# A change to a kernel

A Trainium2 kernel in raw Bass. Each change is traced through the code before it is run; then its result is given, and at the end why.

## The inputs

From the reference program:

~~~python
D_MODEL = 1024
BATCH = 1
SEQ = 1024
DEPTH = 1
MLA_HEADS = 8
QK_NOPE = 64
QK_ROPE = 32
V_HEAD = 64
Q_LORA = 256
KV_LORA = 128
ROPE_THETA = 10000.0
Q_BLOCK = 128
MLA_WIDTH = MLA_HEADS * V_HEAD
RWKV_HEADS = 8
RWKV_HEAD = 64
RWKV_WIDTH = RWKV_HEADS * RWKV_HEAD
DECAY_LORA = 64
A_LORA = 64
GATE_LORA = 128
GN_EPS = 64e-5
N_BRANCHES = 2
MIX_WIDTH = MLA_WIDTH + RWKV_WIDTH
FFN_HIDDEN = 2816
CONV_WIDTH = 3
NORM_EPS = 1e-6
MLA_COLS = Q_LORA + KV_LORA + QK_ROPE
RWKV_COLS = 3 * RWKV_WIDTH + A_LORA + 2 * DECAY_LORA + 2 * GATE_LORA
GATE_COLS = N_BRANCHES * D_MODEL
IN_COLS = MLA_COLS + RWKV_COLS + GATE_COLS
N_MIXERS = 4
D_FF = 4 * D_MODEL
RMS_EPS = 1e-6
CONV_KERNEL = 31
SHORT_CONV = 3
FOX_HEADS = 16
FOX_HEAD_DIM = D_MODEL // FOX_HEADS
GLA_HEADS = 4
GLA_DK = D_MODEL // 2
GLA_DV = D_MODEL
GLA_DK_HEAD = GLA_DK // GLA_HEADS
GLA_DV_HEAD = GLA_DV // GLA_HEADS
GLA_GATE_RANK = 16
GLA_TAU = 16.0
GLA_CHUNK = 64
_drawn_inputs = setup_inputs
def setup_inputs(seed=0):
    out = dict(first_inputs(seed))
    for name, value in second_inputs(seed + 1).items():
        if name != "x":
            out[name + "_2"] = value
    return out
def setup_inputs(seed=0):
    import zlib
    import numpy as np
    out = dict(_drawn_inputs(seed))
    spreads = {}
    factors = {'b_gate': 3.178,
     'q_a_norm_g': 8.0,
     'kv_a_norm_g': 8.0,
     'qn_norm_g': 8.0,
     'qr_norm_g': 8.0,
     'kn_norm_g': 8.0,
     'kr_norm_g': 8.0,
     'w2': 64.0,
     'a0': 14.144,
     'ln_x_b': 30.069,
     'ffn_conv_b': 19.98,
     'a_b_in_2': 67.212,
     'a_conv_b_2': 59.531,
     'a_ln_b_2': 86.914,
     'a_b_out_2': 60.801,
     'a2': 3.703,
     'k_k': 24.317,
     'k_a': 8.0,
     'r_k': 4.833,
     'ln_x_g': 8.0,
     'norm_ffn_g': 5.502,
     'mix_norm_2': 26.4,
     'mlp_norm_2': 3.738,
     'a_ln_g_2': 32.294}
    for name, (base, spread) in spreads.items():
        noise = np.random.default_rng([zlib.crc32(name.encode()), seed]).standard_normal(out[name].shape)
        drawn = base * np.exp(spread * noise) if base else spread * noise
        out[name] = __import__('jax').numpy.asarray(drawn.astype(out[name].dtype))
    for name, factor in factors.items():
        out[name] = (out[name] * factor).astype(out[name].dtype)
    return out
~~~

## The kernel

This version passes the check below. Parts that the changes do not touch are left out, as marked.

~~~python
import math
import numpy as np
import concourse.bass as bass
from concourse import mybir
F32 = mybir.dt.float32
F32R = mybir.dt.float32r
I32 = mybir.dt.int32
OP = mybir.AluOpType
AF = mybir.ActivationFunctionType
AX = mybir.AxisListType.X
S = 1024
KB = 1024
KAPPA = math.exp(-0.5)
VC = {}
def _vcols():
    at = 0
    for name, n in (("norm_mix_g", 8), ("b_gate", 16), ("mu_p", 16), ("mu_n", 16), ("qn_g", 1), ("kn_g", 1),
                    ("q_a_g", 2), ("kv_a_g", 1), ("norm_ffn_g", 8), ("conv_w", 66), ("conv_b", 22),
                    ("mix_norm", 8), ("mlp_norm", 8), ("a_b_in", 16), ("a_conv_w", 248), ("a_conv_b", 8),
                    ("a_ln_g", 8), ("a_ln_b", 8), ("a_b_out", 8)):
        VC[name] = at
        at += n
    return at
NV = _vcols()
ROWS = ["a0", "w0f", "w0b", "k_k", "k_a", "r_k", "ln_g", "ln_b"]
CC = {}
def _ccols():
    at = 0
    for name, n in (("ident", 128), ("ones", 128), ("id64", 64), ("ones2", 2), ("tri", 4 * 128), ("smask", 2 * 256),
                    ("lmask", 4 * 64), ("bm", 64), ("id16", 16), ("bd", 128), ("invf", 16), ("mhalf", 24), ("qscale", 1)):
        CC[name] = at
        at += n
    return at
NC_ = _ccols()
def constants():
# ... lines 36 to 40 left out
    c[:, CC["id64"]:CC["id64"] + 64] = np.tile(np.eye(64), (2, 1))
# ... lines 42 to 67 left out
PANELS = (["mla0", "mla1"] + [f"rw{i}" for i in range(8)] + [f"gt{i}" for i in range(8)] + ["uq", "ukv"]
# ... lines 69 to 72 left out
PIX = {n: i for i, n in enumerate(PANELS)}
CUT = 700
NPE = 5
TILES = (0, 7, 1, 6, 2, 5, 3, 4)
ATT = 0.50
class Engine:
    def __init__(self, sem):
        self.sem, self.n, self.ops, self.seen = sem, 0, [], {}
    def wait(self, *toks):
        for t in toks:
            if t is None:
                continue
            if isinstance(t, list):
                self.wait(*t)
                continue
            sem, val = t
            if self.seen.get(sem.name, 0) < val:
                self.seen[sem.name] = val
                self.ops.append(lambda e, sem=sem, val=val: e.wait_ge(sem, val))
    def do(self, fn, sig=True):
        if not sig:
            self.ops.append(fn)
            return None
        self.n += 1
        self.ops.append(lambda e: fn(e).then_inc(self.sem, 1))
        return (self.sem, self.n)
    def tt(self, out, a, b, op, sig=True):
        return self.do(lambda e: e.tensor_tensor(out, a, b, op), sig)
    def ts(self, out, a, s1, s2, op0, op1=None, sig=True):
        if op1 is None:
            return self.do(lambda e: e.tensor_scalar(out, a, s1, None, op0), sig)
        return self.do(lambda e: e.tensor_scalar(out, a, s1, s2, op0, op1), sig)
    def stt(self, out, a, s, b, op0, op1, sig=True):
        return self.do(lambda e: e.scalar_tensor_tensor(out=out, in0=a, scalar=s, in1=b, op0=op0, op1=op1), sig)
    def copy(self, out, a, sig=True):
        return self.do(lambda e: e.tensor_copy(out, a), sig)
    def red(self, out, a, op, sig=True, negate=False):
        return self.do(lambda e: e.tensor_reduce(out, a, AX, op, negate=negate), sig)
    def recip(self, out, a, sig=True):
        return self.do(lambda e: e.reciprocal(out, a), sig)
    def memset(self, out, v, sig=True):
        return self.do(lambda e: e.memset(out, v), sig)
    def act(self, out, a, f, scale=1.0, bias=0.0, accum=None, sig=True):
        if accum is None:
            return self.do(lambda e: e.activation(out, a, f, bias=bias, scale=scale), sig)
        return self.do(lambda e: e.activation(out, a, f, bias=bias, scale=scale, accum_out=accum), sig)
    def mm(self, out, lhsT, rhs, start, stop, sig=False, free=False):
        return self.do(lambda e: e.matmul(out, lhsT, rhs, start=start, stop=stop, skip_group_check=free), sig)
    def tr(self, out, a, ident, sig=False):
        return self.do(lambda e: e.transpose(out, a, ident), sig)
class Dma:
    def __init__(self, eng, sems):
        self.eng, self.sems, self.k, self.last = eng, sems, 0, {}
    def go(self, out, in_):
        i = self.k % len(self.sems)
        n = self.k // len(self.sems) + 1
        self.k += 1
        sem = self.sems[i]
        if n > 1:
            self.eng.wait((sem, 16 * (n - 1)))
        self.eng.ops.append(lambda e: e.dma_start(out, in_).then_inc(sem, 16))
        self.last[i] = (sem, 16 * n)
        return (sem, 16 * n)
class Banks:
    def __init__(self, aps):
        self.aps, self.free, self.k = aps, [[] for _ in aps], 0
    def take(self, pe):
        i = self.k % len(self.aps)
        self.k += 1
        pe.wait(*self.free[i])
        return i, self.aps[i]
    def done(self, i, *toks):
        self.free[i] = list(toks)
def build(nc, A, out, dbg=None):
    base = -(-nc.sbuf_base // 64) * 64
    def sb(name, kb, shape, dt=F32):
        return nc.alloc_sbuf_tensor_at(name, shape, dt, offset=base + int(kb * 1024))
    T = Engine(nc.alloc_semaphore("s_pe"))
    V = Engine(nc.alloc_semaphore("s_dve"))
    C = Engine(nc.alloc_semaphore("s_act"))
    G = Engine(nc.alloc_semaphore("s_pool"))
    P = Engine(nc.alloc_semaphore("s_sp"))
    ld = Dma(P, [nc.alloc_semaphore(f"s_ld{i}") for i in range(16)])
    st = Dma(G, [nc.alloc_semaphore(f"s_st{i}") for i in range(8)])
    ps = nc.alloc_psum_tensor("ps", [128, 4096], F32)
    bank = [ps[:, 512 * i:512 * (i + 1)] for i in range(8)]
    cc = sb("cc", 195, [128, NC_])
    vc = sb("vc", 195 + 9, [128, NV])
    t_cc = ld.go(cc[:, :], A["consts"])
    t_vc = ld.go(vc[:, :], A["vecs"])
    def K(name, n, o=0):
        return cc[:, CC[name] + o:CC[name] + o + n]
    def vec(name, i=0, p0=0, p1=128):
        return vc[p0:p1, VC[name] + i:VC[name] + i + 1]
    ident, ones = K("ident", 128), K("ones", 128)
    raw = [sb(f"raw{i}", 8 * i, [128, 2048]) for i in range(3)]
    whi = [sb(f"whi{i}", 24 + 16 * i, [128, 2048], F32R) for i in range(2)]
    wlo = [sb(f"wlo{i}", 32 + 16 * i, [128, 2048], F32R) for i in range(2)]
    NP = len(PANELS)
    p_ld, p_sp, p_pe = [None] * NP, [None] * NP, [None] * NP
    state = {"ld": 0, "sp": 0, "end": PIX["wo0"]}
    def load_panels(upto):
        while state["ld"] < min(upto, state["end"]):
            i = state["ld"]
            if i >= 3:
                P.wait(p_sp[i - 3])
            p_ld[i] = ld.go(raw[i % 3][:, :], A["panels"][i])
            state["ld"] += 1
    def split_panels(upto, after=()):
        while state["sp"] < min(upto, state["end"]):
            i = state["sp"]
            load_panels(i + 1)
            C.wait(p_ld[i], p_pe[i - 2] if i >= 2 else None, *after)
            hi = C.act(whi[i % 2][:, :], raw[i % 3][:, :], AF.Copy)
            V.wait(p_ld[i], hi)
            lo = V.tt(wlo[i % 2][:, :], raw[i % 3][:, :], whi[i % 2][:, :].bitcast(F32), OP.subtract)
            p_sp[i] = [hi, lo]
            state["sp"] += 1
            load_panels(i + 3)
    def panel(i):
        split_panels(i + 1)
        T.wait(p_sp[i])
        return whi[i % 2], wlo[i % 2]
    def panel_done(i, tok):
        p_pe[i] = tok
        split_panels(i + 3)
    Hhi = sb("Hhi", 56, [128, 8, S], F32R)
    Hlo = sb("Hlo", 88, [128, 8, S], F32R)
    xT = sb("xT", 120, [128, 8, S])
    ring = Banks(bank)
    def hs(h):
        return slice(512 * h, 512 * (h + 1))
    def cm(w, wcols, mov, kcs, sig=True):
        n0, n1 = wcols
        M = n1 - n0
        b = [ring.take(T) for _ in range(2)]
        for x, kc in enumerate(kcs):
            wk = kc if not isinstance(kc, tuple) else kc[0]
            mk = kc if not isinstance(kc, tuple) else kc[1]
            for q, (wi, mi) in enumerate(((0, 0), (0, 1), (1, 0))):
                for h in range(2):
                    last = x == len(kcs) - 1 and q == 2
                    tok = T.mm(b[h][1][0:M, :], w[wi][:, wk, n0:n1], mov[mi][:, mk, 512 * h:512 * (h + 1)],
                               start=(x == 0 and q == 0), stop=last, sig=last)
                    if last:
                        b[h] = (b[h][0], b[h][1], tok)
        return b
    def split(src, hi, lo, toks_in, toks_free, eng):
        C.wait(toks_in, toks_free)
        a = C.act(hi, src, AF.Copy)
        eng.wait(toks_in, toks_free, a)
        b = eng.tt(lo, src, hi.bitcast(F32), OP.subtract)
        return [a, b]
    def cms(outs, mov, t_mov):
        bs = [[ring.take(T) for _ in range(2)] for _ in outs]
        for kc in range(8):
            T.wait(t_mov[kc])
            for x, (w, (n0, n1)) in enumerate(outs):
                for q, (wi, mi) in enumerate(((0, 0), (0, 1), (1, 0))):
                    for h in range(2):
                        last = kc == 7 and q == 2
                        tok = T.mm(bs[x][h][1][0:n1 - n0, :], w[wi][:, kc, n0:n1],
                                   mov[mi][:, kc, 512 * h:512 * (h + 1)], start=kc == 0 and q == 0, stop=last, sig=last)
                        if last:
                            bs[x][h] = (bs[x][h][0], bs[x][h][1], tok)
        return bs
    def rms(gname, tmp, rs, t_x, t_h, t_rs=None):
        b = [ring.take(T) for _ in range(2)]
        out_t, t_mm = [], [None, None]
        for kc in range(8):
            t = tmp[kc % 2]
            C.wait(t_x[kc], t_mm[kc % 2], t_vc)
            a = C.act(t, xT[:, kc, :], AF.Square)
            T.wait(a, t_cc)
            for h in range(2):
                t_mm[kc % 2] = T.mm(b[h][1], ones, t[:, 512 * h:512 * (h + 1)], kc == 0, kc == 7, sig=h == 1)
            C.wait(t_h)
            a = C.act(Hhi[:, kc, :], xT[:, kc, :], AF.Copy, scale=vec(gname, kc))
            V.wait(t_x[kc], t_vc, t_h, a)
            v = V.stt(Hlo[:, kc, :], xT[:, kc, :], vec(gname, kc), Hhi[:, kc, :].bitcast(F32), OP.mult, OP.subtract)
            out_t.append([a, v])
        V.wait(t_mm[1], t_rs)
        for h in range(2):
            v = V.ts(rs[:, 512 * h:512 * (h + 1)], b[h][1], 1.0 / KB, 1e-6, OP.mult, OP.add)
            ring.done(b[h][0], v)
        C.wait(v)
        a = C.act(rs, rs, AF.Sqrt)
        V.wait(a)
        return out_t, V.recip(rs, rs)
    scr = {}
    def dram(name, shape):
        scr[name] = nc.dram_tensor(name, shape, F32, kind="Internal").ap()
        return scr[name]
    stores = []
    t_x = [ld.go(xT[:, kc, :], A["xT"][:, kc, :]) for kc in range(8)]
    load_panels(3)
    tmp = [sb(f"tmp{i}", 152 + 4 * i, [128, S])[:, :] for i in range(2)]
    rs = sb("rs", 160, [128, S])[:, :]
    mlac = sb("mlac", 164, [128, 8, 416])
    ub = [sb(f"ub{i}", 177.5 + 4.25 * i, [128, S + 2]) for i in range(2)]
    so = [sb(f"so{i}", 186.25 + 4 * i, [128, S]) for i in range(2)]
    c0 = sb("c0", 194.5, [128, 16])
    V.wait(t_vc)
    v = V.tt(c0[:, :], vc[:, VC["mu_p"]:VC["mu_p"] + 16], vc[:, VC["mu_n"]:VC["mu_n"] + 16], OP.add)
    V.wait(v)
    t_c0 = V.ts(c0[:, :], c0[:, :], -1.0, 1.0, OP.mult, OP.add)
    t_pad = []
    for i in range(2):
        V.memset(ub[i][:, 0:1], 0.0)
        t_pad.append(V.memset(ub[i][:, S + 1:S + 2], 0.0))
    t_H, t_rs = rms("norm_mix_g", tmp, rs, t_x, [])
    rst = sb("rst", 194.625, [128, 8])
    V.wait(t_rs, t_H)
    v = V.tt(tmp[0].rearrange("p (j t) -> p j t", j=8), rs.rearrange("p (j t) -> p j t", j=8),
             ident[:, None, :].broadcast_to([128, 8, 128]), OP.mult)
    V.wait(v)
    t_rst = V.red(rst[:, :], tmp[0].rearrange("p (j t) -> p j t", j=8), OP.add)
    t_mlac = [[None, None] for _ in range(8)]
    for i in range(2):
        whi_, wlo_ = panel(PIX[f"mla{i}"])
        W = [x[:, 0:8 * 208].rearrange("p (k n) -> p k n", k=8) for x in (whi_, wlo_)]
        bs, toks = [None] * 8, [None] * 8
        for js in (range(6), range(6, 8)):
            for j in js:
                bs[j] = ring.take(T)
            for kc in range(8):
                T.wait(t_H[kc])
                for j in js:
                    for q, (mi, wi) in enumerate(((0, 0), (0, 1), (1, 0))):
                        tok = T.mm(bs[j][1][:, 0:208], (Hhi, Hlo)[mi][:, kc, 128 * j:128 * (j + 1)], W[wi][:, kc, :],
                                   kc == 0 and q == 0, kc == 7 and q == 2, sig=kc == 7 and q == 2)
                    toks[j] = tok
        for j in range(8):
            C.wait(toks[j], t_rst)
            a = C.act(mlac[:, j, 208 * i:208 * (i + 1)], bs[j][1][:, 0:208], AF.Copy, scale=rst[:, j:j + 1])
            t_mlac[j][i] = a
            ring.done(bs[j][0], a)
        panel_done(PIX[f"mla{i}"], tok)
    rwt = dram("rwt", [16, 128, S])
    RW = [(i // 2, 128 * (i % 2), 128) for i in range(12)] + [(6, 0, 128), (6, 128, 64), (7, 0, 128), (7, 128, 128)]
    t_so = [None, None]
    t_ub = [None, None]
    t_rw = []
    for ch in range(16):
        pi, n0, M = RW[ch]
        i = PIX[f"rw{pi}"]
        whi_, wlo_ = panel(i)
        nn = 192 if pi == 6 else 256
        W = [x[:, 0:8 * nn].rearrange("p (k n) -> p k n", k=8) for x in (whi_, wlo_)]
        b = cm(W, (n0, n0 + M), (Hhi, Hlo), range(8))
        if n0 == 128:
            panel_done(i, b[1][2])
        u, o = ub[ch % 2], so[ch % 2]
        V.wait(t_ub[ch % 2], t_pad[ch % 2], t_rs, b[0][2])
        a = V.tt(u[0:M, 1:513], b[0][1][0:M, :], rs[0:M, 0:512], OP.mult)
        ring.done(b[0][0], a)
        V.wait(b[1][2])
        a = V.tt(u[0:M, 513:1025], b[1][1][0:M, :], rs[0:M, 512:1024], OP.mult)
        ring.done(b[1][0], a)
        V.wait(a, t_so[ch % 2], t_c0, t_pad[ch % 2])
        v = V.ts(o[0:M, :], u[0:M, 1:S + 1], c0[0:M, ch:ch + 1], None, OP.mult)
        V.wait(v)
        v = V.stt(o[0:M, :], u[0:M, 0:S], vec("mu_p", ch, 0, M), o[0:M, :], OP.mult, OP.add)
# ... lines 336 to 355 left out
    qgs = sb("qgs", 157, [128, 1])
    P.wait(t_H, t_rst)
    t_pos = ld.go(pos[:, :], A["pos"])
    t_rg = ld.go(rg[:, :, :], A["rgain"][None, :, :].broadcast_to([128, 2, 32]))
    cs = sb("cs", 152, [128, 2, 8, 16])
    ang = sb("ang", 153, [128, 128])[:, :]
    kk_ = sb("kk_", 153.5, [128, 128])[:, :]
    rr = sb("rr", 154, [128, 128])[:, :]
    posf = sb("posf", 154.5, [128, 8])[:, :]
    V.wait(t_pos, t_H, t_rst, v)
    v = V.copy(posf, pos[:, :])
    V.wait(v, t_cc)
    v = V.tt(ang.rearrange("p (j f) -> p j f", j=8), posf[:, :, None].broadcast_to([128, 8, 16]),
             K("invf", 16)[:, None, :].broadcast_to([128, 8, 16]), OP.mult)
    MAGIC = 12582912.0
    V.wait(v)
    v = V.ts(kk_, ang, 1.0 / (2 * math.pi), MAGIC, OP.mult, OP.add)
    V.wait(v)
    v = V.ts(kk_, kk_, -MAGIC, None, OP.add)
    c1 = 6.28125
    c2 = 2 * math.pi - c1
# ... lines 377 to 384 left out
    V.wait(v)
    v = V.ts(ang, rr, math.pi / 2, -2 * math.pi, OP.is_gt, OP.mult)
    V.wait(v)
    v = V.tt(ang, ang, rr, OP.add)
    V.wait(v)
    v = V.ts(ang, ang, math.pi / 2, lim, OP.add, OP.min)
    V.wait(v)
    v = V.ts(ang, ang, -lim, None, OP.max)
    v2 = V.ts(rr, rr, lim, -lim, OP.min, OP.max)
    C.wait(v, v2)
    a = C.act(cs[:, 0, :, :].rearrange("p j f -> p (j f)"), ang, AF.Sin)
    t_cs = C.act(cs[:, 1, :, :].rearrange("p j f -> p (j f)"), rr, AF.Sin)
    V.wait(t_vc)
    t_qgs = V.tt(qgs[:, :], vec("qn_g"), K("qscale", 1), OP.mult)
    ss = sm[:, 0:24].rearrange("p (j n) -> p j n", j=8)
    rsd = sm[:, 32:56].rearrange("p (j n) -> p j n", j=8)
    t_ss = []
    for j in range(8):
        C.wait(t_mlac[j], t_ub)
        for n, (o, w) in enumerate(((0, 256), (256, 128), (384, 32))):
            a = C.act(sq[:, o + 416 * (j % 2):o + 416 * (j % 2) + w], mlac[:, j, o:o + w], AF.Square,
                      accum=ss[:, j, n:n + 1])
        C.wait(t_ss[-1] if t_ss else None)
        t_ss.append(a)
    V.wait(a)
    for n, w in enumerate((256, 128, 32)):
        v = V.ts(ss[:, :, n:n + 1], ss[:, :, n:n + 1], 1.0 / w, 1e-6, OP.mult, OP.add)
    G.wait(v, t_cc)
    g = G.tt(sm[:, 32:56], sm[:, 0:24], K("mhalf", 24), OP.pow)
    V.wait(g)
    for j in range(8):
        for n, (o, w) in enumerate(((0, 256), (256, 128), (384, 32))):
            v = V.ts(mlac[:, j, o:o + w], mlac[:, j, o:o + w], rsd[:, j, n:n + 1], None, OP.mult)
    def rope(out, src, n, j, t_in, scratch, gain, eng):
        x = scratch[:, 0:32 * n].rearrange("p (n c) -> p n c", n=n)
        m1 = scratch[:, 32 * n:64 * n].rearrange("p (n c) -> p n c", n=n)
        m2 = scratch[:, 64 * n:96 * n].rearrange("p (n c) -> p n c", n=n)
        cb = cs[:, 0, j:j + 1, :].broadcast_to([128, n, 16])
        sb_ = cs[:, 1, j:j + 1, :].broadcast_to([128, n, 16])
        eng.wait(t_in, t_rg, t_cs)
        a_ = eng.tt(x, src, rg[:, gain:gain + 1, :].broadcast_to([128, n, 32]), OP.mult)
# ... lines 426 to 438 left out
    for ch in range(16):
        i = PIX[f"gt{ch // 2}"]
        whi_, wlo_ = panel(i)
        W = [x[:, :].rearrange("p (k n) -> p k n", k=8) for x in (whi_, wlo_)]
# ... lines 443 to 458 left out
    if dbg and dbg[0] == "p1":
        P.wait(t_rw, t_gt, [x for y in t_mlac for x in y])
        P.wait(ld.go(dbg[1]["mlac"], mlac[:, :, :]))
        for c in range(16):
            m = 64 if c == 13 else 128
# ... lines 464 to 469 left out
    QN = sb("QN", 80, [128, 3, 8, 96])
    KN = sb("KN", 89, [128, 3, 8, 96])
    Vs = sb("Vs", 128, [128, 4, 512])
    QTs = [sb(f"QTs{i}", 136 + 8 * i, [96, 2, 8, 128]) for i in range(2)]
    QS = [sb(f"QS{i}", (186, 16)[i], [128, 768]) for i in range(2)]
    KS = [sb(f"KS{i}", (189, 19)[i], [128, 1024]) for i in range(2)]
# ... lines 476 to 478 left out
    for h in range(2):
        for n in range(3):
            gcol = vec("q_a_g", n) if n < 2 else vec("kv_a_g")
            b, ap = ring.take(T)
            for q in range(4):
                tok = T.tr(ap[:, 128 * q:128 * (q + 1)], mlac[:, 4 * h + q, 128 * n:128 * (n + 1)], ident,
                           sig=q == 3)
            C.wait(tok, t_vc, t_Hread)
            hi = cThi[:, n, 512 * h:512 * (h + 1)]
            V.wait(tok)
# ... lines 489 to 502 left out
    def load_a(n):
        if n >= 8:
            return
        j = TILES[n]
        tj = slice(128 * j, 128 * (j + 1))
        P.wait(t_cmr[n - 2] if n >= 2 else None)
        t_cm[n] = ld.go(cmt[n % 2][:, :, :], rwt[0:12, :, tj].rearrange("c p t -> p c t"))
        t_lo[n] = [ld.go(lot[n % 2][:, 0, :], rwt[12, :, tj]), ld.go(lot[n % 2][0:64, 1, :], rwt[13, 0:64, tj]),
                   ld.go(lot[n % 2][:, 2:4, :], rwt[14:16, :, tj].rearrange("c p t -> p c t"))]
# ... lines 512 to 531 left out
        done = []
# ... lines 533 to 546 left out
    def heads_in(j):
# ... lines 548 to 550 left out
        for kc in range(2):
# ... lines 552 to 560 left out
        QS_, KS_ = QS[j % 2], KS[j % 2]
# ... lines 562 to 617 left out
    def fence(stores=True):
        toks = [(E.sem, E.n) for E in (T, V, C, G)] + list(ld.last.values())
        if stores:
            toks += list(st.last.values())
        for E in (T, V, C, G, P):
            E.wait(*toks)
    fence()
    ring.free = [[] for _ in range(8)]
    NF = 10
    rwf = dram("rwf", [8, 128, NF * 512])
    F = [sb(f"F{i}", 20 * i, [128, NF, 512]) for i in range(2)]
    wa = [sb(f"wa{i}", 56 + 16 * i, [128, 8, 512]) for i in range(2)]
    sma = sb("sma", 88, [128, 64])
    def row(name):
        return rows[:, ROWS.index(name), :]
    def heads(x):
        return x.rearrange("p (h c) -> p h c", h=8)
    def over(x, n=64):
        return x[:, :, None].broadcast_to([128, 8, n])
# ... lines 637 to 727 left out
    ring = Banks(bank[0:4])
# ... lines 729 to 764 left out
    D = [Dir(0, 42, 76, 84, 92), Dir(1, 93.75, 154, 186, 162)]
    HH = [(e, p) for e in range(2) for p in range(4)]
    def load_b(d, step):
        if step >= 8:
            return
        x, j = D[d], (step if d == 0 else 7 - step)
        o = L2[d][step % 2]
        P.wait(x.done[step - 2] if step >= 2 else None, t_Fst[j])
        x.tL2[step] = [ld.go(o[:, 0:2, :].rearrange("p f c -> p (f c)"), rwf[j][:, 4 * 512:6 * 512]),
                       ld.go(o[:, 2, :], rwf[j][:, (7 + 2 * d) * 512:(8 + 2 * d) * 512])]
        o = L1[d]
        P.wait(x.rd.get("L1"))
        x.tL[step] = [ld.go(o[:, 0:4, :].rearrange("p f c -> p (f c)"), rwf[j][:, 0:4 * 512]),
                      ld.go(o[:, 4, :], rwf[j][:, (6 + 2 * d) * 512:(7 + 2 * d) * 512])]
# ... lines 779 to 783 left out
    def cols(n):
        return slice(64 * n, 64 * (n + 1))
    def group(d, step):
# ... lines 787 to 830 left out
        for n, (src, tk) in enumerate(((x.At, tA), (x.Bt, tB), (x.Rt, tR), (x.Kt, tK))):
# ... lines 832 to 835 left out
            E = C if n % 2 == 0 else V
# ... lines 837 to 919 left out
        def part(ap, lev, s):
            b_ = 1 << lev
            if len(ap.shape) == 2:
                return ap.rearrange("p (g s b) -> p g s b", s=2, b=b_)[:, :, s, :]
            return ap.rearrange("p h (g s b) -> p h g s b", s=2, b=b_)[:, :, :, s, :]
        def packed(ap, lev):
            return ap[:, 0:256].rearrange("p (h g b) -> p h g b", h=8, b=1 << lev)
        Ys = (x.Y, x.Y2)
        T.wait(rd["X"])
        for lev in (4, 5):
            Y = Ys[lev % 2]
# ... lines 931 to 1055 left out
        x.done[step] = [g, tokO, x.tS, tK]
    qk = [sb(f"qk{i}", 8 * i, [96, 2, S]) for i in range(2)]
    Pb = [sb(f"Pb{i}", 16 + 4 * i, [128, S]) for i in range(2)]
    PT = sb("PT", 24, [128, 8, 256])
# ... lines 1060 to 1064 left out
    def attention():
# ... lines 1066 to 1071 left out
        def load_qk(h):
            if h < 8:
                P.wait(t_S[8 * h - 9] if h >= 2 else None)
                t_qk[h] = ld.go(qk[h % 2][:, :, :], qkd[:, :, h, :].rearrange("m p t -> p m t"))
        def load_v(h):
            if h < 8:
                P.wait(t_O[8 * h - 9] if h >= 2 else None)
                t_Vh[h] = ld.go(Vh[h % 2][:, :, :], vds[:, :, 64 * h:64 * (h + 1)])
        def turn(u, half):
# ... lines 1081 to 1085 left out
            E = (V, C)[half]
# ... lines 1087 to 1137 left out
    def both(d):
        for step in range(8):
            yield from group(d, step)
# ... lines 1141 to 1152 left out
    for _ in att:
        pass
    fence()
    ring = Banks(bank)
    state["end"] = NP
    OB = sb("OB", 178, [128, 8, 512])
# ... lines 1159 to 1162 left out
    for j in range(8):
        V.wait(t_o1[j])
        t_OBw.append(V.tt(OB[:, j, :], OB[:, j, :], OB2[:, j, :], OP.add))
    if dbg and dbg[0] == "rwb":
        P.wait(t_OBw)
        P.wait(ld.go(dbg[1]["ob"], OB[:, :, :]))
# ... lines 1169 to 1171 left out
    t_OA2 = [ld.go(OA2[:, n, :], oas[n]) for n in range(4)]
    load_panels(PIX["wo0"] + 3)
    t_oT = [split(OA2[:, n, :], Hhi[:, n, :], Hlo[:, n, :], t_OA2[n], [], V) for n in range(4)]
    T.wait(t_OBw)
    for n in range(4):
        for h in range(2):
            b, ap = ring.take(T)
            for q in range(4):
                tok = T.tr(ap[:, 128 * q:128 * (q + 1)], OB[:, 4 * h + q, 128 * n:128 * (n + 1)], ident,
                           sig=q == 3)
            s_ = split(ap, Hhi[:, 4 + n, 512 * h:512 * (h + 1)], Hlo[:, 4 + n, 512 * h:512 * (h + 1)], tok, [], V)
# ... lines 1183 to 1194 left out
    def load_gl(i):
        if i < 16:
            n, h = seq[i]
            P.wait(t_glr[i % 2])
            t_gl[i % 2] = [ld.go(gl[i % 2][k], gts[8 * k + n][:, 512 * h:512 * (h + 1)]) for k in range(2)]
    load_gl(0)
    for n in range(8):
        i = PIX[f"wo{n // 2}"]
        whi_, wlo_ = panel(i)
        W = [x[:, :].rearrange("p (k n) -> p k n", k=8) for x in (whi_, wlo_)]
# ... lines 1205 to 1209 left out
        for h in range(2):
# ... lines 1211 to 1222 left out
            t_mix[n][h] = g
    t_H = [split(mix[:, n, :], Hhi[:, n, :], Hlo[:, n, :], t_mix[n], t_wo, V) for n in range(8)]
    xs = [sb(f"xs{i}", 164 + 4 * i, [128, S])[:, :] for i in range(2)]
    t_xs = [None, None]
    t_xsr = [None, None]
    t_x = [None] * 8
    def load_xs(n):
        if n < 8:
            P.wait(t_xsr[n % 2])
            t_xs[n % 2] = ld.go(xs[n % 2], A["xT"][:, n, :])
    P.wait(t_oT)
    load_xs(0)
    for n in range(8):
        i = PIX[f"mg{n // 2}"]
        whi_, wlo_ = panel(i)
        W = [x[:, :].rearrange("p (k n) -> p k n", k=8) for x in (whi_, wlo_)]
        if n == 0:
            W2 = [x[:, :].rearrange("p (k n) -> p k n", k=8) for x in panel(i + 1)]
            first = cms([(W, (0, 128)), (W, (128, 256)), (W2, (0, 128)), (W2, (128, 256))], (Hhi, Hlo), t_H)
        b = first[n] if n < 4 else cm(W, (128 * (n % 2), 128 * (n % 2) + 128), (Hhi, Hlo), range(8))
        if n % 2:
            panel_done(i, b[1][2])
        load_xs(n + 1)
        V.wait(t_xs[n % 2])
        for h in range(2):
            V.wait(b[h][2])
            v = V.tt(xT[:, n, 512 * h:512 * (h + 1)], b[h][1], xs[n % 2][:, 512 * h:512 * (h + 1)], OP.add)
            ring.done(b[h][0], v)
        t_xsr[n % 2] = v
        t_x[n] = v
    t_Hr = b[1][2]
    if dbg and dbg[0] == "x1":
        P.wait(t_x)
        P.wait(ld.go(dbg[1]["x1"], xT[:, :, :]))
        return finish(nc, T, V, C, G, P, ld, st)
    tmp2 = [sb(f"tmq{i}", 172 + 4 * i, [128, S])[:, :] for i in range(2)]
    rs2 = sb("rs2", 198, [128, S])[:, :]
    C.wait(t_oT)
    t_H, t_rs = rms("norm_ffn_g", tmp2, rs2, t_x, t_Hr)
    aH = [sb(f"aH{i}", 152 + 16 * i, [128, 2, S], F32R) for i in range(2)]
    aL = [sb(f"aL{i}", 160 + 16 * i, [128, 2, S], F32R) for i in range(2)]
    gp = sb("gp", 184, [128, S + 2])
    cv = sb("cv", 188.5, [128, S])[:, :]
    t_act = {}
    t_down = {}
    t_gp = None
    t_cv = None
    V.wait(t_H)
    V.memset(gp[:, 0:1], 0.0)
    t_pad2 = V.memset(gp[:, S + 1:S + 2], 0.0)
    C.wait(t_H)
    def down(name, b, tp):
        i = PIX[f"{name}{b}"]
        whi_, wlo_ = panel(i)
        W = [x[:, :].rearrange("p (k n) -> p k n", k=2) for x in (whi_, wlo_)]
        T.wait(t_act[b])
        for n in range(8):
            o = cm(W, (128 * n, 128 * n + 128), (aH[b % 2], aL[b % 2]), range(2))
            for h in range(2):
                V.wait(o[h][2], t_x[n])
                v_ = V.tt(xT[:, n, 512 * h:512 * (h + 1)], o[h][1], xT[:, n, 512 * h:512 * (h + 1)], OP.add)
                ring.done(o[h][0], v_)
            t_x[n] = v_
        t_down[b] = o[1][2]
        panel_done(i, o[1][2])
    for blk in range(11):
        t_act[blk] = []
        for k in range(2):
            ch = 2 * blk + k
            i = PIX[f"f{'ab'[k]}{blk}"]
            whi_, wlo_ = panel(i)
            W = [x[:, :].rearrange("p (k n) -> p k n", k=8) for x in (whi_, wlo_)]
            if ch == 0:
                W2 = [x[:, :].rearrange("p (k n) -> p k n", k=8) for x in panel(i + 1)]
                bg, bu, bg2 = cms([(W, (0, 128)), (W, (128, 256)), (W2, (0, 128))], (Hhi, Hlo), t_H)
            else:
                bg = bg2 if ch == 1 else cm(W, (0, 128), (Hhi, Hlo), range(8))
                bu = cm(W, (128, 256), (Hhi, Hlo), range(8))
            t_Hr = bu[1][2]
            V.wait(t_gp, t_rs)
            for h in range(2):
                V.wait(bg[h][2])
                a = V.tt(gp[:, 1 + 512 * h:513 + 512 * h], bg[h][1], rs2[:, 512 * h:512 * (h + 1)], OP.mult)
                ring.done(bg[h][0], a)
            V.wait(a, t_cv, t_pad2)
            v = V.ts(cv, gp[:, 0:S], vec("conv_w", 3 * ch), vec("conv_b", ch), OP.mult, OP.add)
            V.wait(v)
            v = V.stt(cv, gp[:, 1:S + 1], vec("conv_w", 3 * ch + 1), cv, OP.mult, OP.add)
            V.wait(v)
            v = V.stt(cv, gp[:, 2:S + 2], vec("conv_w", 3 * ch + 2), cv, OP.mult, OP.add)
            t_gp = v
            C.wait(v)
            a = C.act(cv, cv, AF.Silu)
            G.wait(a, t_rs)
            a = G.tt(cv, cv, rs2, OP.mult)
            V.wait(a)
            for h in range(2):
                V.wait(bu[h][2])
                v = V.tt(cv[:, 512 * h:512 * (h + 1)], bu[h][1], cv[:, 512 * h:512 * (h + 1)], OP.mult)
                ring.done(bu[h][0], v)
            panel_done(i, bu[1][2])
            t_cv = split(cv, aH[blk % 2][:, k, :], aL[blk % 2][:, k, :], v, t_down.get(blk - 2), V)
            t_act[blk].append(t_cv)
        if blk:
            down("fd", blk - 1, None)
    down("fd", 10, None)
    if dbg and dbg[0] == "x2":
        P.wait(t_x)
        P.wait(ld.go(dbg[1]["x1"], xT[:, :, :]))
        return finish(nc, T, V, C, G, P, ld, st)
    C.wait(t_down[10], t_cv)
    V.wait(t_down[10], t_cv)
    t_H, t_rs = rms("mix_norm", tmp2, rs2, t_x, t_Hr, t_cv)
    Y = sb("Yc", 152, [128, 8, S])
    uc = [sb(f"uc{i}", 184 + 4.25 * i, [128, S + 30]) for i in range(2)]
    sg_ = sb("sg_", 192.5, [128, 512])[:, :]
    V.wait(t_H)
    V.memset(uc[0][:, 0:30], 0.0)
    t_pad3 = V.memset(uc[1][:, 0:30], 0.0)
    t_uc = [None, None]
    pp = [sb(f"pp{i}", (196.5, 202.5)[i], [128, S - CUT]) for i in range(2)]
    t_pp = [None, None]
    dg = [sb(f"dg{i}", 180 + 0.5 * i, [128, 128]) for i in range(8)]
    dl = [sb(f"dl{i}", 206 + 0.5 * i, [128, 128]) for i in range(2)]
    t_dg = [None] * 8
    def diag(ch):
        out_ = []
        for k in range(NPE):
            C.wait(t_dg[k])
            out_.append(C.act(dg[k][:, :], ident, AF.Copy, scale=vec("a_conv_w", 31 * ch + 31 - NPE + k)))
        return out_
    def last_taps(ch, t_d):
        b = [ring.take(T) for _ in range(2)]
        t_dl = [None, None]
        for k in range(NPE):
            q = 31 - NPE + k
            w = dg[k] if t_d else dl[k % 2]
            if not t_d:
                C.wait(t_dl[k % 2])
                T.wait(C.act(w[:, :], ident, AF.Copy, scale=vec("a_conv_w", 31 * ch + q)))
            else:
                T.wait(t_d[k])
            T.wait(t_u[ch])
            for h in range(2):
                tok = T.mm(b[h][1], w[:, :], uc[ch % 2][:, 512 * h + q:512 * h + 512 + q],
                           k == 0, k == NPE - 1, sig=h == 1)
            if t_d:
                t_dg[k] = tok
            else:
                t_dl[k % 2] = tok
        return b, tok
    def add_taps(ch, b, tok):
        V.wait(tok, t_Y[ch])
        for h in range(2):
            v = V.tt(Y[:, ch, hs(h)], b[h][1], Y[:, ch, hs(h)], OP.add)
            ring.done(b[h][0], v)
        t_uc[ch % 2], t_Y[ch] = [t_uc[ch % 2], tok], v
    t_sg = None
    t_Y, t_u = [None] * 8, [None] * 8
    C.wait(t_H)
    for ch in range(8):
        i = PIX[f"ci{ch}"]
        whi_, wlo_ = panel(i)
        W = [x[:, :].rearrange("p (k n) -> p k n", k=8) for x in (whi_, wlo_)]
        if ch == 0:
            W2 = [x[:, :].rearrange("p (k n) -> p k n", k=8) for x in panel(i + 1)]
            ba, bg, ba2 = cms([(W, (0, 128)), (W, (128, 256)), (W2, (0, 128))], (Hhi, Hlo), t_H)
        else:
            ba = ba2 if ch == 1 else cm(W, (0, 128), (Hhi, Hlo), range(8))
            bg = cm(W, (128, 256), (Hhi, Hlo), range(8))
        lt = last_taps(ch - 1, t_d) if ch else None
        if ch:
            t_uc[(ch - 1) % 2] = [t_uc[(ch - 1) % 2], lt[1]]
        t_Hr = bg[1][2]
        u = uc[ch % 2]
        for h in range(2):
            V.wait(bg[h][2], t_sg, t_rs)
            v = V.tt(sg_, bg[h][1], rs2[:, hs(h)], OP.mult)
            ring.done(bg[h][0], v)
            C.wait(v)
            a = C.act(sg_, sg_, AF.Sigmoid, bias=vec("a_b_in", 8 + ch))
            uh = u[:, 30 + 512 * h:542 + 512 * h]
            V.wait(ba[h][2], t_uc[ch % 2])
            v = V.tt(uh, ba[h][1], rs2[:, hs(h)], OP.mult)
            ring.done(ba[h][0], v)
            V.wait(v, a)
# ... lines 1409 to 1414 left out
        V.wait(t_sg, t_pad3, t_dg if ch == 7 else None)
        v = V.ts(y, u[:, 0:CUT], vec("a_conv_w", 31 * ch), vec("a_conv_b", ch), OP.mult, OP.add)
        n_ = 31 - NPE
        for q in range(1, n_):
# ... lines 1419 to 1421 left out
        C.wait(t_sg, t_pad3, t_dg if ch == 7 else None)
        g = C.act(y, u[:, CUT:S], AF.Identity, scale=vec("a_conv_w", 31 * ch), bias=vec("a_conv_b", ch))
        for q in range(1, n_):
            C.wait(t_pp[q % 2])
            a = C.act(pp[q % 2][:, :], u[:, CUT + q:S + q], AF.Copy, scale=vec("a_conv_w", 31 * ch + q))
            G.wait(g, a)
            g = G.tt(y, y, pp[q % 2][:, :], OP.add)
# ... lines 1429 to 1437 left out
    th = [sb(f"th{i}", 188 + 2 * i, [128, 512])[:, :] for i in range(3)]
    b = [ring.take(T) for _ in range(2)]
    for ch in range(8):
        T.wait(t_Y[ch])
        for h in range(2):
            tok = T.mm(b[h][1], ones, Y[:, ch, hs(h)], ch == 0, ch == 7, sig=h == 1)
    V.wait(tok)
    for h in range(2):
        v = V.ts(mrs[:, hs(h)], b[h][1], 1.0 / KB, None, OP.mult)
        ring.done(b[h][0], v)
    t_mu = v
    b = [ring.take(T) for _ in range(2)]
    t_th = [None] * 3
    k = 0
    t_Yc = [None] * 8
    for ch in range(8):
        E = G if ch in (2, 5, 7) else V
        E.wait(t_mu)
        t_Yc[ch] = E.tt(Y[:, ch, :], Y[:, ch, :], mrs, OP.subtract)
        for h in range(2):
            C.wait(t_Yc[ch], t_th[k % 3])
            a = C.act(th[k % 3], Y[:, ch, hs(h)], AF.Square)
            T.wait(a)
            t_th[k % 3] = T.mm(b[h][1], ones, th[k % 3], ch == 0, ch == 7, sig=True)
            k += 1
    V.wait(t_th, t_Yc)
    for h in range(2):
        v = V.ts(mrs[:, hs(h)], b[h][1], 1.0 / KB, 1e-6, OP.mult, OP.add)
        ring.done(b[h][0], v)
    C.wait(v)
    a = [C.act(mrs[:, hs(h)], mrs[:, hs(h)], AF.Sqrt) for h in range(2)]
    for h in range(2):
        V.wait(a[h])
        v = V.recip(mrs[:, hs(h)], mrs[:, hs(h)])
    V.wait(v)
    t_H = []
    t_Yn = [None] * 8
    for ch in range(8):
        E = G if ch in (2, 4, 6) else V
        E.wait(v)
        t_Yn[ch] = E.tt(Y[:, ch, :], Y[:, ch, :], mrs, OP.mult)
    for ch in range(8):
        C.wait(t_Yn[ch])
        a = C.act(Y[:, ch, :], Y[:, ch, :], AF.Silu, scale=vec("a_ln_g", ch), bias=vec("a_ln_b", ch))
        t_H.append(split(Y[:, ch, :], Hhi[:, ch, :], Hlo[:, ch, :], a, t_Hr, V))
    for n in range(8):
        i = PIX[f"co{n // 2}"]
        whi_, wlo_ = panel(i)
        W = [x[:, :].rearrange("p (k n) -> p k n", k=8) for x in (whi_, wlo_)]
        if n == 0:
            W2 = [x[:, :].rearrange("p (k n) -> p k n", k=8) for x in panel(i + 1)]
            first = cms([(W, (0, 128)), (W, (128, 256)), (W2, (0, 128)), (W2, (128, 256))], (Hhi, Hlo), t_H)
        b = first[n] if n < 4 else cm(W, (128 * (n % 2), 128 * (n % 2) + 128), (Hhi, Hlo), range(8))
        if n % 2:
            panel_done(i, b[1][2])
        for h in range(2):
            V.wait(b[h][2], t_x[n])
            v = V.stt(xT[:, n, hs(h)], b[h][1], vec("a_b_out", n), xT[:, n, hs(h)], OP.add, OP.add)
            ring.done(b[h][0], v)
        t_x[n] = v
    t_Hr = b[1][2]
    if dbg and dbg[0] == "x3":
        P.wait(t_x)
        P.wait(ld.go(dbg[1]["x1"], xT[:, :, :]))
        return finish(nc, T, V, C, G, P, ld, st)
    t_H, t_rs = rms("mlp_norm", tmp2, rs2, t_x, t_Hr)
    rt = [sb(f"rt{i}", 184 + 4 * i, [128, S])[:, :] for i in range(2)]
    t_rt = [None, None]
    t_act.clear()
    t_down.clear()
    C.wait(t_H)
    V.wait(t_H)
    for blk in range(16):
        t_act[blk] = []
        i = PIX[f"mu{blk}"]
        whi_, wlo_ = panel(i)
        W = [x[:, :].rearrange("p (k n) -> p k n", k=8) for x in (whi_, wlo_)]
        if blk == 0:
            bs = cms([(W, (0, 128)), (W, (128, 256))], (Hhi, Hlo), t_H)
        else:
            bs = [cm(W, (128 * k, 128 * k + 128), (Hhi, Hlo), range(8)) for k in range(2)]
        ra = []
        for k in range(2):
            V.wait(t_rt[k], t_rs)
            for h in range(2):
                V.wait(bs[k][h][2])
                v = V.stt(rt[k][:, hs(h)], bs[k][h][1], 0.0, rs2[:, hs(h)], OP.max, OP.mult)
                ring.done(bs[k][h][0], v)
            ra.append(v)
        panel_done(i, bs[1][1][2])
        for k in range(2):
            C.wait(ra[k])
            v = C.act(rt[k], rt[k], AF.Square)
            t_rt[k] = split(rt[k], aH[blk % 2][:, k, :], aL[blk % 2][:, k, :], v, t_down.get(blk - 2), V)
            t_act[blk].append(t_rt[k])
        if blk:
            down("md", blk - 1, None)
    down("md", 15, None)
    for n in range(8):
        P.wait(t_x[n])
        ld.go(out[:, n, :], xT[:, n, :])
    return finish(nc, T, V, C, G, P, ld, st)
def finish(nc, T, V, C, G, P, ld, st):
    with nc.Block() as block:
        @block.tensor
        def _(e):
            for f in T.ops:
                f(e)
        @block.vector
        def _(e):
            for f in V.ops:
                f(e)
        @block.scalar
        def _(e):
            for f in C.ops:
                f(e)
        @block.gpsimd
        def _(e):
            for f in G.ops:
                f(e)
            for sem, v in st.last.values():
                e.wait_ge(sem, v)
        @block.sync
        def _(e):
            for f in P.ops:
                f(e)
            for sem, v in ld.last.values():
                e.wait_ge(sem, v)
def lay_out(x, positions, norm_mix_g, w_in, b_gate, q_a_norm_g, kv_a_norm_g, w_uq, w_ukv, qn_norm_g,
            qr_norm_g, kn_norm_g, kr_norm_g, shift_mu, w0, w2, a0, a2, g2, k_k, k_a, r_k, ln_x_g,
            ln_x_b, w_o, w_merge, norm_ffn_g, w_ffn_gate, w_ffn_up, ffn_conv_w, ffn_conv_b, w_ffn_down,
            mix_norm_2, mlp_norm_2, mlp_w1_2, mlp_w2_2, a_w_in_2, a_b_in_2, a_conv_w_2, a_conv_b_2,
            a_ln_g_2, a_ln_b_2, a_w_out_2, a_b_out_2, **unused):
    ar = {}
    x = np.asarray(x)
    ar["xT"] = np.ascontiguousarray(x[0].T.reshape(8, 128, S).transpose(1, 0, 2))
    ar["consts"] = constants()
    V = np.zeros((128, NV), np.float32)
    def put(name, v):
        v = np.asarray(v)
        n = v.shape[0] // 128
        V[:, VC[name]:VC[name] + n] = v.reshape(n, 128).T
    def cols(name, i, v):
        V[:v.shape[0], VC[name] + i] = v
    put("norm_mix_g", norm_mix_g[0])
    put("b_gate", np.asarray(b_gate)[0].reshape(-1))
    cuts = [128 * i for i in range(13)] + [1664, 1728, 1856, 1984]
# ... lines 1585 to 1593 left out
    put("kv_a_g", kv_a_norm_g[0])
    put("norm_ffn_g", norm_ffn_g[0])
    for c in range(22):
        for m in range(3):
            cols("conv_w", 3 * c + m, np.asarray(ffn_conv_w)[0, m, 128 * c:128 * (c + 1)])
    put("conv_b", ffn_conv_b[0])
    put("mix_norm", mix_norm_2[0])
    put("mlp_norm", mlp_norm_2[0])
    put("a_b_in", a_b_in_2[0])
    for c in range(8):
# ... lines 1604 to 1610 left out
    PW = np.zeros((len(PANELS), 128, 2048), np.float32)
    def pan(name, *ws):
        w = np.concatenate([np.asarray(w) for w in ws], axis=1)
        k = w.shape[0] // 128
        w = w.reshape(k, 128, -1).transpose(1, 0, 2).reshape(128, -1)
        PW[PIX[name], :, :w.shape[1]] = w
# ... lines 1617 to 1619 left out
    R = wi[:, 416:2400]
# ... lines 1621 to 1661 left out
def kernel(**inputs):
    import concourse.bacc as _bacc
    from concourse.bass_utils import run_bass_kernel_spmd as _run
    arrays = lay_out(**inputs)
    nc = _bacc.Bacc("TRN2", target_bir_lowering=False, num_devices=1)
    args = {n: nc.dram_tensor(f"in_{n}", a.shape, mybir.dt.from_np(a.dtype), kind="ExternalInput").ap()
            for n, a in arrays.items()}
    out = nc.dram_tensor("out_y", (128, 8, S), F32, kind="ExternalOutput").ap()
    build(nc, args, out)
    r = _run(nc, [{f"in_{n}": a for n, a in arrays.items()}], core_ids=[0])
    y = r.results[0]["out_y"]
    return np.ascontiguousarray(y.transpose(2, 1, 0).reshape(1, S, KB))
~~~

## The check

Each version is built for the chip and then run in the instruction-level simulator with its race detector on. The run must end, and the outputs must be finite and agree with the reference within bounds. A version can fail by a data race, a semaphore race, a deadlock, NaN or inf, wrong values, a read of memory that it has not written, or a refusal by the build. The simulator fills memory that was never written with NaN and refuses most reads of bytes that still belong to an earlier tile.

## Change 1, to the kernel above

~~~diff
--- before.py
+++ after.py
@@ -158,7 +158,6 @@
     bank = [ps[:, 512 * i:512 * (i + 1)] for i in range(8)]
     cc = sb("cc", 195, [128, NC_])
     vc = sb("vc", 195 + 9, [128, NV])
-    t_cc = ld.go(cc[:, :], A["consts"])
     t_vc = ld.go(vc[:, :], A["vecs"])
     def K(name, n, o=0):
         return cc[:, CC[name] + o:CC[name] + o + n]
@@ -237,34 +236,44 @@
                             bs[x][h] = (bs[x][h][0], bs[x][h][1], tok)
         return bs
     def rms(gname, tmp, rs, t_x, t_h, t_rs=None):
-        b = [ring.take(T) for _ in range(2)]
-        out_t, t_mm = [], [None, None]
+        out_t, t_sum = [], [None, None]
         for kc in range(8):
-            t = tmp[kc % 2]
-            C.wait(t_x[kc], t_mm[kc % 2], t_vc)
+            t = tmp[kc % 2] if kc else rs
+            C.wait(t_x[kc], t_sum[kc % 2], t_rs, t_vc)
             a = C.act(t, xT[:, kc, :], AF.Square)
-            T.wait(a, t_cc)
-            for h in range(2):
-                t_mm[kc % 2] = T.mm(b[h][1], ones, t[:, 512 * h:512 * (h + 1)], kc == 0, kc == 7, sig=h == 1)
+            if kc:
+                G.wait(a, t_sum)
+                t_sum[kc % 2] = G.tt(rs, rs, t, OP.add)
+            else:
+                t_sum[1] = a
             C.wait(t_h)
             a = C.act(Hhi[:, kc, :], xT[:, kc, :], AF.Copy, scale=vec(gname, kc))
             V.wait(t_x[kc], t_vc, t_h, a)
             v = V.stt(Hlo[:, kc, :], xT[:, kc, :], vec(gname, kc), Hhi[:, kc, :].bitcast(F32), OP.mult, OP.subtract)
             out_t.append([a, v])
-        V.wait(t_mm[1], t_rs)
-        for h in range(2):
-            v = V.ts(rs[:, 512 * h:512 * (h + 1)], b[h][1], 1.0 / KB, 1e-6, OP.mult, OP.add)
-            ring.done(b[h][0], v)
-        C.wait(v)
-        a = C.act(rs, rs, AF.Sqrt)
-        V.wait(a)
-        return out_t, V.recip(rs, rs)
+        def finish_rs():
+            b = [ring.take(T) for _ in range(2)]
+            T.wait(t_sum, t_cc)
+            for h in range(2):
+                tok = T.mm(b[h][1], ones, rs[:, hs(h)], True, True, sig=True)
+            V.wait(tok)
+            for h in range(2):
+                v = V.ts(rs[:, hs(h)], b[h][1], 1.0 / KB, 1e-6, OP.mult, OP.add)
+                ring.done(b[h][0], v)
+            C.wait(v)
+            a = C.act(rs, rs, AF.Sqrt)
+            V.wait(a)
+            return V.recip(rs, rs)
+        return out_t, finish_rs
     scr = {}
     def dram(name, shape):
         scr[name] = nc.dram_tensor(name, shape, F32, kind="Internal").ap()
         return scr[name]
     stores = []
-    t_x = [ld.go(xT[:, kc, :], A["xT"][:, kc, :]) for kc in range(8)]
+    t_x = [ld.go(xT[:, kc, :], A["xT"][:, kc, :]) for kc in range(4)]
+    load_panels(1)
+    t_x += [ld.go(xT[:, kc, :], A["xT"][:, kc, :]) for kc in range(4, 8)]
+    t_cc = ld.go(cc[:, :], A["consts"])
     load_panels(3)
     tmp = [sb(f"tmp{i}", 152 + 4 * i, [128, S])[:, :] for i in range(2)]
     rs = sb("rs", 160, [128, S])[:, :]
@@ -280,13 +289,7 @@
     for i in range(2):
         V.memset(ub[i][:, 0:1], 0.0)
         t_pad.append(V.memset(ub[i][:, S + 1:S + 2], 0.0))
-    t_H, t_rs = rms("norm_mix_g", tmp, rs, t_x, [])
-    rst = sb("rst", 194.625, [128, 8])
-    V.wait(t_rs, t_H)
-    v = V.tt(tmp[0].rearrange("p (j t) -> p j t", j=8), rs.rearrange("p (j t) -> p j t", j=8),
-             ident[:, None, :].broadcast_to([128, 8, 128]), OP.mult)
-    V.wait(v)
-    t_rst = V.red(rst[:, :], tmp[0].rearrange("p (j t) -> p j t", j=8), OP.add)
+    t_H, finish_rs = rms("norm_mix_g", tmp, rs, t_x, [])
     t_mlac = [[None, None] for _ in range(8)]
     for i in range(2):
         whi_, wlo_ = panel(PIX[f"mla{i}"])
@@ -302,11 +305,19 @@
                         tok = T.mm(bs[j][1][:, 0:208], (Hhi, Hlo)[mi][:, kc, 128 * j:128 * (j + 1)], W[wi][:, kc, :],
                                    kc == 0 and q == 0, kc == 7 and q == 2, sig=kc == 7 and q == 2)
                     toks[j] = tok
-        for j in range(8):
-            C.wait(toks[j], t_rst)
-            a = C.act(mlac[:, j, 208 * i:208 * (i + 1)], bs[j][1][:, 0:208], AF.Copy, scale=rst[:, j:j + 1])
-            t_mlac[j][i] = a
-            ring.done(bs[j][0], a)
+            if i == 0 and js[0] == 0:
+                t_rs = finish_rs()
+                rst = sb("rst", 194.625, [128, 8])
+                V.wait(t_rs, t_H)
+                v = V.tt(tmp[0].rearrange("p (j t) -> p j t", j=8), rs.rearrange("p (j t) -> p j t", j=8),
+                         ident[:, None, :].broadcast_to([128, 8, 128]), OP.mult)
+                V.wait(v)
+                t_rst = V.red(rst[:, :], tmp[0].rearrange("p (j t) -> p j t", j=8), OP.add)
+            for j in js:
+                C.wait(toks[j], t_rst)
+                a = C.act(mlac[:, j, 208 * i:208 * (i + 1)], bs[j][1][:, 0:208], AF.Copy, scale=rst[:, j:j + 1])
+                t_mlac[j][i] = a
+                ring.done(bs[j][0], a)
         panel_done(PIX[f"mla{i}"], tok)
     rwt = dram("rwt", [16, 128, S])
     RW = [(i // 2, 128 * (i % 2), 128) for i in range(12)] + [(6, 0, 128), (6, 128, 64), (7, 0, 128), (7, 128, 128)]
@@ -1258,7 +1269,7 @@
     tmp2 = [sb(f"tmq{i}", 172 + 4 * i, [128, S])[:, :] for i in range(2)]
     rs2 = sb("rs2", 198, [128, S])[:, :]
     C.wait(t_oT)
-    t_H, t_rs = rms("norm_ffn_g", tmp2, rs2, t_x, t_Hr)
+    t_H, finish_rs = rms("norm_ffn_g", tmp2, rs2, t_x, t_Hr)
     aH = [sb(f"aH{i}", 152 + 16 * i, [128, 2, S], F32R) for i in range(2)]
     aL = [sb(f"aL{i}", 160 + 16 * i, [128, 2, S], F32R) for i in range(2)]
     gp = sb("gp", 184, [128, S + 2])
@@ -1295,6 +1306,7 @@
             if ch == 0:
                 W2 = [x[:, :].rearrange("p (k n) -> p k n", k=8) for x in panel(i + 1)]
                 bg, bu, bg2 = cms([(W, (0, 128)), (W, (128, 256)), (W2, (0, 128))], (Hhi, Hlo), t_H)
+                t_rs = finish_rs()
             else:
                 bg = bg2 if ch == 1 else cm(W, (0, 128), (Hhi, Hlo), range(8))
                 bu = cm(W, (128, 256), (Hhi, Hlo), range(8))
@@ -1332,7 +1344,7 @@
         return finish(nc, T, V, C, G, P, ld, st)
     C.wait(t_down[10], t_cv)
     V.wait(t_down[10], t_cv)
-    t_H, t_rs = rms("mix_norm", tmp2, rs2, t_x, t_Hr, t_cv)
+    t_H, finish_rs = rms("mix_norm", tmp2, rs2, t_x, t_Hr, t_cv)
     Y = sb("Yc", 152, [128, 8, S])
     uc = [sb(f"uc{i}", 184 + 4.25 * i, [128, S + 30]) for i in range(2)]
     sg_ = sb("sg_", 192.5, [128, 512])[:, :]
@@ -1387,6 +1399,7 @@
         if ch == 0:
             W2 = [x[:, :].rearrange("p (k n) -> p k n", k=8) for x in panel(i + 1)]
             ba, bg, ba2 = cms([(W, (0, 128)), (W, (128, 256)), (W2, (0, 128))], (Hhi, Hlo), t_H)
+            t_rs = finish_rs()
         else:
             ba = ba2 if ch == 1 else cm(W, (0, 128), (Hhi, Hlo), range(8))
             bg = cm(W, (128, 256), (Hhi, Hlo), range(8))
@@ -1500,7 +1513,7 @@
         P.wait(t_x)
         P.wait(ld.go(dbg[1]["x1"], xT[:, :, :]))
         return finish(nc, T, V, C, G, P, ld, st)
-    t_H, t_rs = rms("mlp_norm", tmp2, rs2, t_x, t_Hr)
+    t_H, finish_rs = rms("mlp_norm", tmp2, rs2, t_x, t_Hr)
     rt = [sb(f"rt{i}", 184 + 4 * i, [128, S])[:, :] for i in range(2)]
     t_rt = [None, None]
     t_act.clear()
@@ -1514,6 +1527,7 @@
         W = [x[:, :].rearrange("p (k n) -> p k n", k=8) for x in (whi_, wlo_)]
         if blk == 0:
             bs = cms([(W, (0, 128)), (W, (128, 256))], (Hhi, Hlo), t_H)
+            t_rs = finish_rs()
         else:
             bs = [cm(W, (128 * k, 128 * k + 128), (Hhi, Hlo), range(8)) for k in range(2)]
         ra = []
~~~

### Trace

1. Hunks in order.
 - Load of `consts` removed from the top; it is reissued after the `xT` loads.
 - `rms`: squares are summed by `G.tt(rs, rs, t, OP.add)` instead of eight matmul pairs; kc 0 writes its square straight into `rs`. The rest becomes a closure `finish_rs`, with two PSUM banks taken later.
 - Load order: `xT` 0-3, panel 0, `xT` 4-7, `consts`, panels 1-2.
 - `rst` computation moves into the mla loop, after the matmuls of the first six banks; the drain of the banks moves inside the `js` loop.
 - `norm_ffn_g`, `mix_norm`, `mlp_norm`: `finish_rs()` is called after the first `cms`.

2. DMA counts. `Dma.go` cycles 16 semaphores. Now `vecs` is 0, `xT` 0-3 are 1-4, panel 0 is 5, `xT` 4-7 are 6-9, `consts` is 10, panels 1 and 2 are 11 and 12. Before, there were also 13 loads, so later indices are unchanged and no semaphore is shared here. `load_panels(1)` needs `raw`, `state` and `p_ld`, all defined above.

3. Who reads `cc` before it lands? The `rms` loop uses only `vec(...)`, guarded by `t_vc`. `ones` is first read in `finish_rs`, after `T.wait(t_sum, t_cc)`. `ident` is read by V after `V.wait(t_rs, t_H)`, and `t_rs` follows `V.wait(tok)`, which follows that T wait. Covered. `finish_rs` reads `t_cc` as a variable of `build`, assigned before the first call.

4. The sum, by hand.
 - kc 0: t is `rs`; C squares into it; `t_sum[1] = a`.
 - kc 1: t is `tmp[1]`; C waits `t_sum[1]`, its own token; G waits `a` and the list `t_sum`, so kc 0 is finished; `t_sum[1]` becomes G's token.
 - kc 2: `tmp[0]`, first use, `t_sum[0]` is None; G waits both entries, so kc 1's add has completed before `rs` is reread.
 - kc 3: C waits `t_sum[1]`, the add that read `tmp[1]` at kc 1.
 - kc 7: C waits kc 5's add; G waits kc 6's and kc 5's.
 Does G read `rs` behind its own write unguarded? The Trainium skill warns that consecutive Pool instructions are no barrier between cores, but here each add waits on the previous add's semaphore. The operands are fp32 in SBUF, with no PSUM operand on G.

5. `finish_rs`. T waits G's last two tokens; two fp32 matmuls with start and stop True write 512 columns each to separate banks, so each opens and closes its own group. The product sums the 128 partitions of an already summed `rs`, the same quantity as eight accumulated products apart from rounding. Could V overwrite `rs` half 0 while half 1 is being read? `tok` is the second matmul's; matmuls complete in program order by the Trainium skill, and V waits for it before either `V.ts`. Then C takes the root after V's token, and V the reciprocal after C's.

6. Banks in the mla loop, counted from 0. First `js` takes 0-5, `finish_rs` takes 6 and 7. The drain of j 0-5 records `ring.done` for 0-5 before j 6 and 7 take 0 and 1. For i = 1: 2-7 are taken; 2-5 were drained, and 6, 7 were released by V in `finish_rs`. Then j 6 and 7 take 0 and 1, whose new drain tokens were recorded. `Banks.take` reads the recorded tokens at trace time, and none is stale.

7. Cycle in the mla loop? The T queue holds six groups, then the `ones` matmuls, then j 6 and 7, which wait for C drains that wait for `t_rst`. `t_rst` needs only the `ones` matmuls, ahead in T's queue, and C's root, ahead of the drains in C's queue. C's split of panel 0 precedes both and waits only its load. No cycle.

8. `tmp[0]` is overwritten by V for `rst`. Its last reader is now G at kc 6; `t_rs` follows `T.wait(t_sum)`, so that read is complete. Later tenants from 152 up, `cs`, `ang` and `qgs`, are behind `t_rst`, or on C behind `t_mlac`, hence behind `t_rst`; this covers `tmp[1]` too. `rst` occupies 32 bytes at 194.625, ends below 195, and is created once.

9. Banks later.
 - `norm_ffn_g`: `cms` takes six, `finish_rs` the other two; ch 0 drains `bg` and `bu`; ch 1 takes the banks of `bg`, already recorded. `bg2` drains in ch 1 before ch 2 reaches its banks.
 - `mix_norm`: six plus two; ch 1 takes the `ba` banks for `bg`, and `last_taps` the old `bg` banks; ch 2's `ba` takes `ba2`'s, drained in ch 1. Where `add_taps` is called is left out, but ch 2 takes the three pairs other than the one `last_taps` held.
 - `mlp_norm`: four plus two of eight.
 V and C in `finish_rs` sit behind the splits of the panels that `cms` needs, and before `panel_done`, so no cycle arises.

10. `rs2` at 198-202 is now written early, by C at kc 0. Is an old reader alive?
 - `norm_ffn_g`: it lies over the tail of `cc` (195 plus 1851 columns, 7404 bytes). The four-way `tri` and mask users precede the fence. Any gate buffer of the merge phase, placement left out, is consumed before `t_mix`; `t_x[0]` needs matmuls of `cms`, which reads all of `t_H`, itself after all `t_mix`. C waits `t_x[0]`.
 - `mix_norm`: V and G read `rs2` in the FFN; `t_cv` goes in as `t_rs`, C waits it, and V's subtract lies behind G's last product through `V.wait(a)`.
 - `mlp_norm`: no `t_rs` is passed. Conv readers are on V, long before the `V.stt` that made `t_x[0]`. Readers of `mrs`, wherever it lies, precede the activations that feed `co`, which precede `t_x[0]`.

11. `tmp2` at 172-180, now read by G instead of T. `aH[1]` (168-176, each 8 KiB) and `aL[1]` (176-184) are written from blk 1, after blk 0 used `rs2`, so after the adds. `Y[5]` and `Y[6]` are written at ch 5 and 6, also after `t_rs`. `gp`, `uc` and `rt` begin at 184, clear of it.

12. Names: `V.wait(t_gp, t_rs)`, the conv `V.wait(..., t_rs)` and the `mlp` one all come after the new assignment. `tok` in `finish_rs` is local, so `panel_done(..., tok)` still gets the last panel matmul of j 7.

13. Removed waits: `V.wait(t_mm[1], t_rs)` becomes `V.wait(tok)` plus C's wait on `t_rs`; T's per-chunk waits vanish with the matmuls. The riskiest new access is C's early write of `rs2` in `mlp_norm`, closed by `C.wait(t_x[kc], ...)`; next is G's in-place add, closed by `G.wait(a, t_sum)`. No fault was found; a pass is forecast, with residual doubt in the unseen lines.

Verdict before the run: it passes the check (chance of passing: 90 in 100).

### Result

The version passed the check.

## Why change 1 passed

A near version failed with a data race:

~~~text
PsumBankConflict: PSUM bank conflict (core 0): Activation READ(ps) and the earlier PE WRITE(ps) both use PSUM bank 0, partitions 0-31, and nothing orders them: the earlier instruction is PE instruction #191 and engine Activation is only synchronized with PE instructions through #146.
Prior Instruction I-416 :  PE Matmult out=[dt.float32@ps_set:[[4096, 128], [1, 208]]] in=[dt.float32r@whi0_54_set+1456:[[2048, 128], [1, 208]], dt.float32r@Hlo_59_set+7936:[[8192, 128], [1, 128]]] start_tensor_calc=False stop_tensor_calc=True tile_size=(128, 128) tile_position=(0, 0)  update:S[s_pe]++1
[cut]
~~~

From that version to this one:

~~~diff
--- before.py
+++ after.py
@@ -306,18 +306,17 @@
                                    kc == 0 and q == 0, kc == 7 and q == 2, sig=kc == 7 and q == 2)
                     toks[j] = tok
-            if i or js[0]:
-                continue
-            t_rs = finish_rs()
-            rst = sb("rst", 194.625, [128, 8])
-            V.wait(t_rs, t_H)
-            v = V.tt(tmp[0].rearrange("p (j t) -> p j t", j=8), rs.rearrange("p (j t) -> p j t", j=8),
-                     ident[:, None, :].broadcast_to([128, 8, 128]), OP.mult)
-            V.wait(v)
-            t_rst = V.red(rst[:, :], tmp[0].rearrange("p (j t) -> p j t", j=8), OP.add)
-        for j in range(8):
-            C.wait(toks[j], t_rst)
-            a = C.act(mlac[:, j, 208 * i:208 * (i + 1)], bs[j][1][:, 0:208], AF.Copy, scale=rst[:, j:j + 1])
-            t_mlac[j][i] = a
-            ring.done(bs[j][0], a)
+            if i == 0 and js[0] == 0:
+                t_rs = finish_rs()
+                rst = sb("rst", 194.625, [128, 8])
+                V.wait(t_rs, t_H)
+                v = V.tt(tmp[0].rearrange("p (j t) -> p j t", j=8), rs.rearrange("p (j t) -> p j t", j=8),
+                         ident[:, None, :].broadcast_to([128, 8, 128]), OP.mult)
+                V.wait(v)
+                t_rst = V.red(rst[:, :], tmp[0].rearrange("p (j t) -> p j t", j=8), OP.add)
+            for j in js:
+                C.wait(toks[j], t_rst)
+                a = C.act(mlac[:, j, 208 * i:208 * (i + 1)], bs[j][1][:, 0:208], AF.Copy, scale=rst[:, j:j + 1])
+                t_mlac[j][i] = a
+                ring.done(bs[j][0], a)
         panel_done(PIX[f"mla{i}"], tok)
     rwt = dram("rwt", [16, 128, S])
~~~

The place most easily broken is the bank ring in the mla loop. In pass i = 0 the first `js` takes banks 0-5, `finish_rs` takes 6 and 7, so j = 6 and 7 come round to banks 0 and 1. `Banks.take` waits only for tokens already recorded by `ring.done` when it is called. In the passing version `for j in js:` sits inside the `js` loop, so `ring.done(bs[j][0], a)` for j = 0-5 runs first and PE waits for the drains of banks 0 and 1.

In the near version `for j in range(8):` followed both groups, so those banks still held an empty record when taken again. The message fits. Offset 7936 in `Hlo` is 7·1024 + 6·128, so kc 7, j = 6, in bank 0. Six groups of 24 matmuls plus the two in `finish_rs` make 146, the point through which Activation is synchronized by way of `t_rst`; then 7·6 + 3 more gives #191. The Activation read is likely the drain of j = 0. The deciding rule comes from the code of `Banks`; the message reports the conflict, and the Trainium skill says two engines on one bank and quadrant must be ordered. Before the change, `rms` held its pair first and released it before the loop, and all eight groups fitted eight banks.

The trace in hindsight. The forecast was right. Step 6 decided it: banks 0-5, then 6 and 7, then 0 and 1 again only after the drains of j 0-5 were recorded; the recount gives the same, and k = 10 to 15 for banks 2-7 in pass i = 1. Step 13 ranks the early write of `rs2` as the riskiest access and does not name the bank reuse, which the near version shows to be the fragile place. Step 9 rests on the left-out `add_taps` call, and step 10 on the unprinted placement of the gate buffers and of `mrs`; the pass settles those doubts for the simulator only. The chip was not run.

To carry over. When an allocation from a bank ring is inserted inside a loop, count which banks the later takes come round to, and check that each one's release is recorded before `take` is called, not merely somewhere in the loop.
